# A change to a kernel

A Trainium2 kernel in Tile for eight cores. Each change is traced through the code before it is run; then its result is given, and at the end why.

## The inputs

From the reference program:

~~~python
D_MODEL = 2048
BATCH = 1
SEQ = 256
DEPTH = 1
S5_WIDTH = D_MODEL // 2
S5_GROUP = 16
S5_GROUPS = S5_WIDTH // S5_GROUP
S5_STATE = 64
LRU_WIDTH = D_MODEL // 2
LRU_BLOCKS = 16
LRU_BLOCK = LRU_WIDTH // LRU_BLOCKS
CONV_WIDTH = 4
LRU_C = 8.0
HEAD_DIM = 128
N_HEADS = 8
ATTN_WIDTH = N_HEADS * HEAD_DIM
Q_BLOCK = 128
N_BRANCH = 3
D_FF = 4 * D_MODEL
IN_COLS = S5_WIDTH + LRU_WIDTH + 3 * ATTN_WIDTH + N_BRANCH * D_MODEL
EPS = 1e-6
kernel_name = "hybrid_s5_rglru_stickbreak_gated"
~~~

The reference program's inputs, by name, type and shape, before any split over the cores:

~~~text
x: bfloat16 [1, 256, 2048]
norm_mix_g: bfloat16 [1, 2048]
w_in: bfloat16 [1, 2048, 11264]
b_gate: bfloat16 [1, 6144]
s5_lam_re: bfloat16 [1, 64, 64]
s5_lam_im: bfloat16 [1, 64, 64]
s5_log_dt: bfloat16 [1, 64]
s5_b_re: bfloat16 [1, 64, 64, 16]
s5_b_im: bfloat16 [1, 64, 64, 16]
s5_c_re: bfloat16 [1, 64, 16, 64]
s5_c_im: bfloat16 [1, 64, 16, 64]
s5_d: bfloat16 [1, 1024]
s5_w_glu: bfloat16 [1, 1024, 1024]
s5_b_glu: bfloat16 [1, 1024]
lru_conv_w: bfloat16 [1, 4, 1024]
lru_conv_b: bfloat16 [1, 1024]
lru_w_r: bfloat16 [1, 16, 64, 64]
lru_b_r: bfloat16 [1, 16, 64]
lru_w_i: bfloat16 [1, 16, 64, 64]
lru_b_i: bfloat16 [1, 16, 64]
lru_lambda: bfloat16 [1, 1024]
w_br_s5: bfloat16 [1, 1024, 2048]
w_br_lru: bfloat16 [1, 1024, 2048]
w_br_attn: bfloat16 [1, 1024, 2048]
w_out: bfloat16 [1, 2048, 2048]
norm_mlp_g: bfloat16 [1, 2048]
w_up: bfloat16 [1, 2048, 8192]
w_down: bfloat16 [1, 8192, 2048]
final_norm_g: bfloat16 [2048]
~~~

## The kernel

This version passes the check below.

~~~python
import contextlib
import itertools
import math
from concourse import mybir, bass
bf = mybir.dt.bfloat16
f32 = mybir.dt.float32
i32 = mybir.dt.int32
AX = ("core_a", "core_b", "hbm")
OP = mybir.AluOpType
AF = mybir.ActivationFunctionType
MAGIC = 12582912.0
TWO_PI = 2.0 * math.pi
def input_shard_spec():
    return {
        "s5_lam_re": (None, AX, None), "s5_lam_im": (None, AX, None), "s5_log_dt": (None, AX),
        "s5_b_re": (None, AX, None, None), "s5_b_im": (None, AX, None, None),
        "s5_c_re": (None, AX, None, None), "s5_c_im": (None, AX, None, None),
        "s5_d": (None, AX), "s5_w_glu": (None, None, AX), "s5_b_glu": (None, AX),
        "lru_conv_w": (None, None, AX), "lru_conv_b": (None, AX),
        "lru_w_r": (None, AX, None, None), "lru_b_r": (None, AX, None),
        "lru_w_i": (None, AX, None, None), "lru_b_i": (None, AX, None), "lru_lambda": (None, AX),
        "w_br_s5": (None, None, AX), "w_br_lru": (None, None, AX), "w_br_attn": (None, None, AX),
        "w_out": (None, None, AX), "norm_mlp_g": (None, AX),
        "w_up": (None, None, AX), "w_down": (None, AX, None),
    }
def kernel(tc, ins, outs):
    nc = tc.nc
    out = outs[0]
    with contextlib.ExitStack() as st:
        pool = st.enter_context(tc.sbuf_pool(name="sb", bufs=1))
        pp = st.enter_context(tc.psum_pool(name="ps", bufs=1))
        wpool = st.enter_context(tc.sbuf_pool(name="wp", bufs=1))
        es = contextlib.ExitStack()
        early = es.enter_context(tc.sbuf_pool(name="early", bufs=1))
        prs = contextlib.ExitStack()
        prep = prs.enter_context(tc.sbuf_pool(name="prep", bufs=1))
        late = None
        def G(shape, dt, name):
            return pool.tile(shape, dt, name=name)
        def P(shape, dt, name, bufs=1):
            return prep.tile(shape, dt, name=name, bufs=bufs)
        def T(shape, dt, name, bufs=1):
            return (late or early).tile(shape, dt, name=name, bufs=bufs)
        BANKS = {"a": 3, "b": 2, "c": 3}
        ring = itertools.cycle("acacacbb")
        def ps(shape, dt=f32, tag=None):
            tag = tag or next(ring)
            return pp.tile(shape, dt, name="ps" + tag, tag="ps" + tag, bufs=BANKS[tag])
        def W(shape, name, offset):
            return wpool.tile(shape, bf, name=name, offset=offset)
        st.enter_context(tc.manual_schedule(engines={mybir.EngineType.PE, mybir.EngineType.Pool, mybir.EngineType.SP}))
        ge_all = G([128, 8, 256], bf, "ge_all")
        y_all = [G([128, 8, 256], bf, f"y_all{b}") for b in range(3)]
        m_all = [G([128, 8, 2, 128], bf, f"m_all{h}") for h in range(2)]
        hg_all = [G([128, 8, 2, 128], bf, f"hg_all{h}") for h in range(2)]
        shared = [ge_all, *y_all, *m_all, *hg_all]
        V = nc.vector
        ident = G([128, 128], bf, "ident")
        nc.gpsimd.memset(ident[:], 1.0)
        nc.gpsimd.affine_select(out=ident[:], in_=ident[:], pattern=[[-1, 128]], compare_op=OP.is_equal, fill=0.0, base=0, channel_multiplier=1)
        ti = T([128, 64], i32, "ti")
        nc.gpsimd.iota(ti[:], pattern=[[1, 64]], base=0, channel_multiplier=0)
        tf = T([128, 64], f32, "tf")
        nc.vector.tensor_copy(out=tf[:], in_=ti[:])
        mod16 = G([128, 128], i32, "mod16")
        nc.gpsimd.iota(mod16[:], pattern=[[1, 128]], base=0, channel_multiplier=15)
        nc.vector.tensor_scalar(out=mod16[:], in0=mod16[:], scalar1=15, scalar2=None, op0=OP.bitwise_and)
        ones16 = G([128, 128], f32, "ones16")
        nc.vector.tensor_scalar(out=ones16[:], in0=mod16[:], scalar1=0, scalar2=None, op0=OP.is_equal)
        mC = T([128, 2], f32, "mC")
        mi = T([128, 2], i32, "mi")
        nc.gpsimd.iota(mi[:], pattern=[[16, 2]], base=0, channel_multiplier=1)
        V.tensor_scalar(out=mi[:], in0=mi[:], scalar1=16, scalar2=None, op0=OP.bitwise_and)
        V.tensor_scalar(out=mC[:], in0=mi[:], scalar1=0, scalar2=None, op0=OP.is_equal)
        mB = T([128, 2], f32, "mB")
        nc.gpsimd.memset(mB[:], 1.0)
        nc.gpsimd.affine_select(out=mB[:], in_=mB[:], pattern=[[-64, 2]], compare_op=OP.is_ge, fill=0.0, base=0, channel_multiplier=1)
        nc.gpsimd.affine_select(out=mB[:], in_=mB[:], pattern=[[64, 2]], compare_op=OP.is_ge, fill=0.0, base=63, channel_multiplier=-1)
        m4 = T([128, 4], f32, "m4")
        nc.gpsimd.memset(m4[:], 1.0)
        nc.gpsimd.affine_select(out=m4[:], in_=m4[:], pattern=[[-32, 4]], compare_op=OP.is_ge, fill=0.0, base=0, channel_multiplier=1)
        nc.gpsimd.affine_select(out=m4[:], in_=m4[:], pattern=[[32, 4]], compare_op=OP.is_ge, fill=0.0, base=31, channel_multiplier=-1)
        cmask = T([128, 128], bf, "cmask")
        nc.gpsimd.memset(cmask[:], 0.0)
        nc.gpsimd.affine_select(out=cmask[:], in_=cmask[:], pattern=[[-1, 128]], compare_op=OP.is_gt, fill=-2e5, base=0, channel_multiplier=1)
        neghalf = G([128, 2], f32, "neghalf")
        nc.gpsimd.memset(neghalf[:], -0.5)
        zerosf = T([128, 256], f32, "zerosf")
        nc.vector.memset(zerosf[:], 0.0)
        tbl0 = nc.scalar.preload_act_table_set("natural_log_exp_and_others")
        SYNC = mybir.DependencyInfo(mybir.DependencyClass.Sync, mybir.DependencyReason.DATA)
        hist = []
        def load(dst, src, us, paced=True, hold=None):
            d = nc.sync.dma_start(out=dst, in_=src)
            if hold is not None:
                tc.add_manual_dep(d.ins, hold.ins.name, SYNC, reason="after the exchange is sent")
            if paced:
                acc = 0.0
                for i in range(len(hist) - 1, -1, -1):
                    if acc >= 2.4:
                        tc.add_manual_dep(d.ins, hist[i][0].ins.name, SYNC, reason="bounded DMA queue")
                        break
                    acc += hist[i][1]
            hist.append((d, us))
        pid = nc.sync.partition_id()
        x2 = ins["x"][0].rearrange("(h p) n -> p h n", p=128)
        xt = P([128, 2, 2048], bf, "xt")
        for h in range(2):
            for c in range(2):
                load(xt[:, h, c * 1024:(c + 1) * 1024], x2[:, h, c * 1024:(c + 1) * 1024], 0.78, False)
        w_in = ins["w_in"][0].rearrange("(j p) n -> p j n", p=128)
        wn = [W([128, 16, 128], f"wn{i}", 4096 * i) for i in range(5)]
        wg = [W([128, 16, 256], f"wg{i}", 20480 + 8192 * i) for i in range(3)]
        def load_n(i, parts=1, paced=True):
            n = 16 // parts
            for q in range(parts):
                load(wn[i][:, n * q:n * q + n], w_in[:, n * q:n * q + n, bass.ds(pid * 128 + 1024 * i, 128)], 2.92 / parts, paced)
        load_n(0, 2, False)
        RA = T([25, 128], bf, "RA")
        RB = T([17, 128], bf, "RB")
        nc.scalar.dma_start(out=RA[16:20, :], in_=ins["s5_lam_re"][0].rearrange("(a g) p -> a (g p)", g=2))
        nc.scalar.dma_start(out=RA[20:24, :], in_=ins["s5_lam_im"][0].rearrange("(a g) p -> a (g p)", g=2))
        ldt = T([4, 2], bf, "ldt")
        nc.scalar.dma_start(out=ldt[:], in_=ins["s5_log_dt"][0].rearrange("(a g) -> a g", g=2))
        nc.scalar.dma_start(out=RA[0:16, :], in_=ins["norm_mix_g"][0].rearrange("(a b) -> a b", b=128))
        nc.scalar.dma_start(out=RA[24:25, :], in_=ins["lru_lambda"][:])
        gq = nc.gpsimd
        Bn = T([128, 2, 4, 16], bf, "Bn")
        Cn = T([128, 2, 64], bf, "Cn")
        for i, n in enumerate(("s5_b_re", "s5_b_im")):
            gq.dma_start(out=Bn[:, i], in_=ins[n][0].rearrange("(k g) p c -> (g p) k c", g=2))
        for i, n in enumerate(("s5_c_re", "s5_c_im")):
            gq.dma_start(out=Cn[:, i], in_=ins[n][0].rearrange("g c p -> (g c) p"))
        for b in range(3):
            nc.sync.dma_start(out=RB[2 * b:2 * b + 2, :], in_=ins["b_gate"][0, bass.ds(pid * 256 + 2048 * b, 256)].rearrange("(c d) -> c d", d=128))
        for i in (2, 3, 4, 1):
            load_n(i)
        wglu = G([128, 8, 128], bf, "wglu")
        load(wglu[:], ins["s5_w_glu"][0].rearrange("(j p) n -> p j n", p=128), 1.46)
        for i in (2, 1, 0):
            for q in range(2):
                load(wg[i][:, 8 * q:8 * q + 8], w_in[:, 8 * q:8 * q + 8, bass.ds(pid * 256 + 5120 + 2048 * i, 256)], 1.6)
        wbr = [G([128, 8, 256], bf, f"wbr{i}") for i in range(3)]
        for i, n in ((2, "w_br_attn"), (1, "w_br_lru"), (0, "w_br_s5")):
            load(wbr[i][:], ins[n][0].rearrange("(j p) n -> p j n", p=128), 1.6)
        xo = G([128, 2, 256], bf, "xo")
        load(xo[:], x2[:, :, bass.ds(pid * 256, 256)], 0.4)
        wout = G([128, 16, 256], bf, "wout")
        wo = ins["w_out"][0].rearrange("(j p) n -> p j n", p=128)
        for q in range(2):
            load(wout[:, 8 * q:8 * q + 8], wo[:, 8 * q:8 * q + 8], 1.6)
        wup = G([128, 16, 1024], bf, "wup")
        wu = ins["w_up"][0].rearrange("(j p) n -> p j n", p=128)
        def load_up(q, hold=None):
            for k in range(2):
                load(wup[:, 8 * k:8 * k + 8, 256 * q:256 * q + 256], wu[:, 8 * k:8 * k + 8, 256 * q:256 * q + 256], 1.6, hold=hold if k == 0 else None)
        wdn = [W([128, 8, 512], f"wdn{q}", (0, 8192, 20480, 28672)[q]) for q in range(4)]
        wd = ins["w_down"][0].rearrange("(j p) n -> p j n", p=128)
        def load_dn(q, hold=None):
            for k in range(2):
                load(wdn[q][:, 4 * k:4 * k + 4], wd[:, 4 * k:4 * k + 4, 512 * q:512 * q + 512], 1.6, hold=hold if k == 0 else None)
        warm = ps([128, 128], tag="c")
        for _ in range(70):
            nc.tensor.matmul(warm[:], lhsT=ident[:], rhs=ident[:], start=True, stop=True)
        R3 = T([4, 2, 64], bf, "R3")
        nc.vector.tensor_copy(out=R3[:], in_=ldt[:].unsqueeze(2).to_broadcast([4, 2, 64]))
        pT = ps([128, 29], bf, tag="b")
        nc.tensor.transpose(out=pT[:, 4:29], in_=RA[:], identity=ident[0:25, 0:25])
        nc.tensor.transpose(out=pT[:, 0:4], in_=R3[:].rearrange("a b c -> a (b c)"), identity=ident[0:4, 0:4])
        pc = G([128, 29], f32, "pc")
        V.tensor_copy(out=pc[:], in_=pT[:])
        g1 = lambda j: pc[:, 4 + j:5 + j]
        ss = T([128, 2, 2], f32, "ss")
        junk = P([128, 1024], bf, "junk")
        junk2 = P([128, 1024], bf, "junk2")
        for h in range(2):
            nc.scalar.activation(out=junk[:], in_=xt[:, h, 1024:2048], func=AF.Square, scale=2048 ** -0.5, accum_out=ss[:, h, 0:1])
            V.scalar_tensor_tensor(out=junk2[:], in0=xt[:, h, 0:1024], scalar=1.0 / 2048, in1=xt[:, h, 0:1024], op0=OP.mult, op1=OP.mult, accum_out=ss[:, h, 1:2])
        ms = T([128, 2], f32, "ms")
        rstd1 = T([128, 2], f32, "rstd1")
        diag = T([128, 2, 128], bf, "diag")
        xT = G([128, 16, 256], bf, "xT")
        for h in range(2):
            V.tensor_scalar(out=ms[:, h:h + 1], in0=ss[:, h, 0:1], scalar1=ss[:, h, 1:2], scalar2=1e-6, op0=OP.add, op1=OP.add)
            pw_i = nc.gpsimd.tensor_tensor(out=rstd1[:, h:h + 1], in0=ms[:, h:h + 1], in1=neghalf[:, 0:1], op=OP.pow)
            V.tensor_scalar(out=diag[:, h], in0=ident[:], scalar1=rstd1[:, h:h + 1], scalar2=None, op0=OP.mult)
        NOSYNC = mybir.DependencyInfo(mybir.DependencyClass.NoSync, mybir.DependencyReason.DATA)
        def after(inst, *prev):
            for p in prev:
                tc.add_manual_dep(inst.ins, p.ins.name, NOSYNC, reason="issue order")
            return inst
        def late_dma(out, in_):
            after(nc.gpsimd.dma_start(out=out, in_=in_), pw_i)
        late_dma(out=RB[9:10, :], in_=ins["s5_d"][:])
        late_dma(out=RB[10:14, :], in_=ins["lru_conv_w"][0])
        late_dma(out=RB[14:15, :], in_=ins["lru_conv_b"][:])
        late_dma(out=RB[15:16, :], in_=ins["lru_b_r"][:].rearrange("a b c -> a (b c)"))
        late_dma(out=RB[16:17, :], in_=ins["lru_b_i"][:].rearrange("a b c -> a (b c)"))
        late_dma(out=RB[8:9, :], in_=ins["s5_b_glu"][:])
        late_dma(out=RB[6:8, :], in_=ins["norm_mlp_g"][0].rearrange("(a b) -> a b", b=128))
        wrn = T([128, 2, 64], bf, "wrn")
        for i, n in enumerate(("lru_w_r", "lru_w_i")):
            late_dma(out=wrn[:, i], in_=ins[n][0].rearrange("n j k -> (n j) k"))
        for j in range(16):
            px = ps([128, 256], tag="a")
            for h in range(2):
                nc.tensor.matmul(px[:, 128 * h:128 * h + 128], lhsT=xt[:, h, 128 * j:128 * j + 128], rhs=diag[:, h], start=True, stop=True)
            if j % 2:
                V.tensor_scalar(out=xT[:, j], in0=px[:], scalar1=g1(j), scalar2=None, op0=OP.mult)
            else:
                nc.scalar.activation(out=xT[:, j], in_=px[:], func=AF.Copy, scale=g1(j))
        def proj(w, c0=0, rev=False):
            p = ps([128, 256], tag="a")
            for j in range(16):
                nc.tensor.matmul(p[:], lhsT=w[:, j, c0:c0 + 128], rhs=xT[:, j], start=(j == 0), stop=(j == 15))
            return p
        pu = proj(wn[0])
        us = T([128, 256], bf, "us")
        nc.scalar.activation(out=us[:], in_=pu[:], func=AF.Copy)
        lam = pc[:, 28:29]
        la = T([128, 8], f32, "la")
        V.scalar_tensor_tensor(out=la[:, 0:1], in0=lam, scalar=-1.0, in1=lam, op0=OP.mult, op1=OP.max)
        after(nc.scalar.activation(out=la[:, 1:2], in_=la[:, 0:1], func=AF.Exp, scale=-1.0), tbl0)
        ln_i = nc.scalar.activation(out=la[:, 2:3], in_=la[:, 1:2], func=AF.Ln, bias=1.0)
        nc.vector.tensor_scalar(out=la[:, 3:4], in0=lam, scalar1=-1.0, scalar2=0.0, op0=OP.mult, op1=OP.max)
        nc.vector.tensor_scalar(out=la[:, 4:5], in0=la[:, 3:4], scalar1=la[:, 2:3], scalar2=-4.0, op0=OP.add, op1=OP.mult)
        mlru = la[:, 4:5]
        V.tensor_scalar(out=la[:, 5:6], in0=mlru, scalar1=2.0, scalar2=None, op0=OP.mult)
        mlru2 = la[:, 5:6]
        lre, lim, ldtc = pc[:, 20:24], pc[:, 24:28], pc[:, 0:4]
        sp = T([128, 24, 4], f32, "sp")
        S = lambda i: sp[:, i, :]
        dt_, zr, fr = S(0), S(1), S(2)
        after(nc.scalar.activation(out=dt_, in_=ldtc, func=AF.Exp), tbl0)
        V.tensor_tensor(out=zr, in0=lre, in1=dt_, op=OP.mult)
        V.tensor_tensor(out=S(3), in0=lim, in1=dt_, op=OP.mult)
        V.tensor_scalar(out=S(3), in0=S(3), scalar1=1.0 / TWO_PI, scalar2=None, op0=OP.mult)
        V.tensor_scalar(out=S(4), in0=S(3), scalar1=MAGIC, scalar2=MAGIC, op0=OP.add, op1=OP.subtract)
        V.tensor_tensor(out=fr, in0=S(3), in1=S(4), op=OP.subtract)
        pw = T([128, 3, 4, 4], f32, "pw")
        jb = tf[:, 1:5].unsqueeze(2).to_broadcast([128, 4, 4])
        V.tensor_tensor(out=pw[:, 2], in0=jb, in1=zr.unsqueeze(1).to_broadcast([128, 4, 4]), op=OP.mult)
        V.tensor_tensor(out=pw[:, 0], in0=jb, in1=fr.unsqueeze(1).to_broadcast([128, 4, 4]), op=OP.mult)
        V.tensor_scalar(out=pw[:, 1], in0=pw[:, 0], scalar1=0.25, scalar2=None, op0=OP.add)
        rnd0 = T([128, 2, 4, 4], f32, "rnd0")
        V.tensor_scalar(out=rnd0[:], in0=pw[:, 0:2], scalar1=MAGIC, scalar2=MAGIC, op0=OP.add, op1=OP.subtract)
        V.tensor_tensor(out=rnd0[:], in0=pw[:, 0:2], in1=rnd0[:], op=OP.subtract)
        rj = T([128, 4, 4], f32, "rj")
        rj_i = nc.scalar.activation(out=rj[:], in_=pw[:, 2], func=AF.Exp)
        ph = P([128, 2, 4, 64], f32, "ph")
        rnd = P([128, 2, 4, 64], f32, "rnd")
        V.tensor_tensor(out=ph[:, 0], in0=tf[:].unsqueeze(1).to_broadcast([128, 4, 64]), in1=rnd0[:, 0, 3].unsqueeze(2).to_broadcast([128, 4, 64]), op=OP.mult)
        V.tensor_scalar(out=ph[:, 1], in0=ph[:, 0], scalar1=0.25, scalar2=None, op0=OP.add)
        V.tensor_scalar(out=rnd[:], in0=ph[:], scalar1=MAGIC, scalar2=MAGIC, op0=OP.add, op1=OP.subtract)
        V.tensor_tensor(out=rnd[:], in0=ph[:], in1=rnd[:], op=OP.subtract)
        KS = TWO_PI * (1 - 1e-7)
        tbl1 = after(nc.scalar.preload_act_table_set("silu_and_others"), rj_i, ln_i)
        tr = T([128, 2, 4, 4], f32, "tr")
        after(nc.scalar.activation(out=S(5), in_=fr, func=AF.Sin, scale=math.pi), tbl1)
        tr_i = nc.scalar.activation(out=tr[:], in_=rnd0[:], func=AF.Sin, scale=KS)
        tab = T([128, 2, 4, 64], bf, "tab")
        tab_i = nc.scalar.activation(out=tab[:], in_=rnd[:], func=AF.Sin, scale=KS)
        th_i = nc.scalar.activation(out=S(6), in_=zr, func=AF.Tanh, scale=0.5)
        for i_ in (tr_i, tab_i, th_i):
            after(i_, tbl1)
        after(nc.scalar.preload_act_table_set("gelu_apprx_tanh_and_others"), tab_i, th_i, tr_i)
        lp = T([128, 2, 4, 4], f32, "lp")
        V.tensor_tensor(out=lp[:, 0], in0=rj[:], in1=tr[:, 1], op=OP.mult)
        V.tensor_tensor(out=lp[:, 1], in0=rj[:], in1=tr[:, 0], op=OP.mult)
        dec = T([128, 4, 2, 64], f32, "dec")
        nc.gpsimd.tensor_copy(out=dec[:].rearrange("p k i m -> p k (i m)"), in_=rj[:, 3].unsqueeze(2).to_broadcast([128, 4, 128]))
        nc.gpsimd.memset(dec[:, :, :, 0:1], 0.0)
        cexp = P([128, 2, 2, 64], bf, "cexp")
        V.tensor_tensor(out=cexp[:], in0=Cn[:].unsqueeze(2).to_broadcast([128, 2, 2, 64]), in1=mC[:].unsqueeze(1).unsqueeze(3).to_broadcast([128, 2, 2, 64]), op=OP.mult)
        pct = ps([128, 2, 4, 32], tag="b")
        for i in range(2):
            nc.tensor.matmul(pct[:, i].rearrange("p a b -> p (a b)"), lhsT=cexp[:, i].rearrange("p a b -> p (a b)"), rhs=ident[:], start=True, stop=True)
        ct = P([128, 2, 4, 32], f32, "ct")
        nc.scalar.activation(out=ct[:], in_=pct[:], func=AF.Copy)
        cpad = P([128, 2, 4, 128], bf, "cpad")
        nc.gpsimd.memset(cpad[:], 0.0)
        for k in range(4):
            for i in range(2):
                nc.scalar.activation(out=cpad[:, i, k, 32 * k:32 * k + 32], in_=pct[:, i, k], func=AF.Copy, scale=(1.0, -1.0)[i])
        cab = T([128, 2, 4, 4, 32], bf, "cab")
        u4 = P([128, 2, 4, 4, 32], f32, "u4")
        cb4 = lambda i: ct[:, i].unsqueeze(1).to_broadcast([128, 4, 4, 32])
        lb4 = lambda i: lp[:, i].unsqueeze(3).to_broadcast([128, 4, 4, 32])
        nc.gpsimd.tensor_tensor(out=u4[:, 0], in0=cb4(0), in1=lb4(0), op=OP.mult)
        nc.gpsimd.tensor_tensor(out=u4[:, 1], in0=cb4(1), in1=lb4(1), op=OP.mult)
        nc.gpsimd.tensor_tensor(out=cab[:, 0], in0=u4[:, 0], in1=u4[:, 1], op=OP.subtract)
        u5 = P([128, 2, 4, 4, 32], f32, "u5")
        nc.gpsimd.tensor_tensor(out=u5[:, 0], in0=cb4(0), in1=lb4(1), op=OP.mult)
        nc.gpsimd.tensor_tensor(out=u5[:, 1], in0=cb4(1), in1=lb4(0), op=OP.mult)
        nc.gpsimd.tensor_tensor(out=cab[:, 1], in0=u5[:, 0], in1=u5[:, 1], op=OP.add)
        cst = contextlib.ExitStack()
        cc = cst.enter_context(tc.collective(replica_groups=[list(range(8))], shared_outs=[t[:] for t in shared], sems=len(shared)))
        sems = iter(cc.sems)
        def exch(dst, src, **kw):
            sem = next(sems)
            inc = cc.remote_dma_broadcast_einops(dst, src, remote_sem=sem, **kw)
            trig = cc.last_trigger
            cc.wait_inc(sem, inc, acquire=[dst])
            return trig
        qk = T([128, 2, 256], bf, "qk")
        def qkproj(i):
            p = proj(wn[2 + i])
            if i == 0:
                nc.scalar.activation(out=qk[:, i], in_=p[:], func=AF.Copy)
            else:
                V.tensor_copy(out=qk[:, i], in_=p[:])
        qkproj(0)
        qkproj(1)
        V.tensor_scalar(out=S(7), in0=S(6), scalar1=-1.0, scalar2=1.0, op0=OP.mult, op1=OP.add)
        V.reciprocal(out=S(8), in_=S(7))
        V.scalar_tensor_tensor(out=S(9), in0=S(6), scalar=2.0, in1=S(8), op0=OP.mult, op1=OP.mult)
        V.scalar_tensor_tensor(out=S(10), in0=S(5), scalar=-2.0, in1=S(5), op0=OP.mult, op1=OP.mult)
        V.scalar_tensor_tensor(out=S(11), in0=S(10), scalar=1.0, in1=S(9), op0=OP.add, op1=OP.mult)
        nre, nim = S(12), lp[:, 1, 0]
        V.tensor_tensor(out=nre, in0=S(11), in1=S(10), op=OP.add)
        V.tensor_tensor(out=S(13), in0=lre, in1=lre, op=OP.mult)
        V.tensor_tensor(out=S(14), in0=lim, in1=lim, op=OP.mult)
        V.tensor_tensor(out=S(13), in0=S(13), in1=S(14), op=OP.add)
        V.reciprocal(out=S(14), in_=S(13))
        V.tensor_tensor(out=S(15), in0=nre, in1=lre, op=OP.mult)
        V.tensor_tensor(out=S(16), in0=nim, in1=lim, op=OP.mult)
        V.tensor_tensor(out=S(15), in0=S(15), in1=S(16), op=OP.add)
        V.tensor_tensor(out=S(17), in0=nim, in1=lre, op=OP.mult)
        V.tensor_tensor(out=S(18), in0=nre, in1=lim, op=OP.mult)
        V.tensor_tensor(out=S(17), in0=S(17), in1=S(18), op=OP.subtract)
        kre, kim = S(19), S(20)
        V.tensor_tensor(out=kre, in0=S(15), in1=S(14), op=OP.mult)
        V.tensor_tensor(out=kim, in0=S(17), in1=S(14), op=OP.mult)
        pbb = P([128, 2, 4, 4, 16], f32, "pbb")
        t4 = P([128, 2, 3, 4, 16], f32, "t4")
        bc = lambda a: a.unsqueeze(2).to_broadcast([128, 4, 16])
        def cmul(o_re, o_im, a_re, a_im, b_re, b_im, t0, t1):
            V.tensor_tensor(out=o_re, in0=a_re, in1=b_re, op=OP.mult)
            V.tensor_tensor(out=t0, in0=a_im, in1=b_im, op=OP.mult)
            V.tensor_tensor(out=o_im, in0=a_re, in1=b_im, op=OP.mult)
            V.tensor_tensor(out=t1, in0=a_im, in1=b_re, op=OP.mult)
            V.tensor_tensor(out=o_re, in0=o_re, in1=t0, op=OP.subtract)
            V.tensor_tensor(out=o_im, in0=o_im, in1=t1, op=OP.add)
        cmul(pbb[:, 0, 0], pbb[:, 1, 0], Bn[:, 0], Bn[:, 1], bc(kre), bc(kim), t4[:, 0, 0], t4[:, 1, 0])
        b3 = lambda i: pbb[:, i, 0].unsqueeze(1).to_broadcast([128, 3, 4, 16])
        l3 = lambda i: lp[:, i, 0:3].unsqueeze(3).to_broadcast([128, 3, 4, 16])
        cmul(pbb[:, 0, 1:4], pbb[:, 1, 1:4], b3(0), b3(1), l3(0), l3(1), t4[:, 0], t4[:, 1])
        pbe = P([128, 32, 2, 16], bf, "pbe")
        V.tensor_tensor(out=pbe[:], in0=pbb[:].rearrange("p i j k c -> p (i j k) c").unsqueeze(2).to_broadcast([128, 32, 2, 16]),
                        in1=mB[:].unsqueeze(1).unsqueeze(3).to_broadcast([128, 32, 2, 16]), op=OP.mult)
        pbf = pbe[:].rearrange("p (i j k) g c -> p i j k (g c)", i=2, j=4)
        bT = T([128, 2, 4, 128], bf, "bT")
        for i in range(2):
            pb = ps([128, 4, 128], tag="b")
            for j in range(4):
                for k in range(4):
                    nc.tensor.matmul(pb[32 * k:32 * k + 32, j], lhsT=pbf[:, i, j, k], rhs=ident[:], start=True, stop=True, tile_position=(0, 32 * k))
            if i:
                V.tensor_copy(out=bT[:, i], in_=pb[:])
            else:
                nc.scalar.activation(out=bT[:, i], in_=pb[:], func=AF.Copy)
        pv = ps([128, 2, 128], tag="a")
        vv = T([128, 2, 128], bf, "vv")
        for h in range(2):
            for j in range(16):
                nc.tensor.matmul(pv[:, h], lhsT=xT[:, j, 128 * h:128 * h + 128], rhs=wn[4][:, j], start=(j == 0), stop=(j == 15))
        nc.scalar.activation(out=vv[:], in_=pv[:], func=AF.Copy, scale=0.5)
        pT = ps([128, 17], bf, tag="b")
        nc.tensor.transpose(out=pT[:], in_=RB[:], identity=ident[0:17, 0:17])
        pd = G([128, 17], f32, "pd")
        V.tensor_copy(out=pd[:], in_=pT[:])
        hb = G([128, 12], f32, "hb")
        V.tensor_scalar(out=hb[:, 0:9], in0=pd[:, 0:9], scalar1=0.5, scalar2=None, op0=OP.mult)
        V.tensor_scalar(out=hb[:, 9:11], in0=pd[:, 15:17], scalar1=0.5, scalar2=None, op0=OP.mult)
        g2 = lambda c: pd[:, 6 + c:7 + c]
        dg = T([128, 128], bf, "dg")
        V.tensor_scalar(out=dg[:], in0=ident[:], scalar1=pd[:, 9:10], scalar2=None, op0=OP.mult)
        u4k = T([128, 4, 256], bf, "u4k")
        for k in range(4):
            V.tensor_scalar(out=u4k[:, k], in0=us[:], scalar1=m4[:, k:k + 1], scalar2=None, op0=OP.mult)
        u4j = u4k[:].rearrange("p k (m j) -> p k j m", j=4)
        usj = us[:].rearrange("p (m j) -> p j m", j=4)
        pS = ps([128, 4, 2, 64], tag="b")
        for k in range(4):
            for i in range(2):
                for j in range(4):
                    nc.tensor.matmul(pS[:, k, i], lhsT=bT[:, i, 3 - j], rhs=u4j[:, k, j], start=(j == 0), stop=(j == 3))
        cb = tab[:, 1].unsqueeze(2).to_broadcast([128, 4, 2, 64])
        sb_ = tab[:, 0].unsqueeze(2).to_broadcast([128, 4, 2, 64])
        mc = T([128, 4, 2, 64], f32, "mc")
        msn = T([128, 4, 2, 64], f32, "msn")
        V.tensor_tensor(out=mc[:], in0=pS[:], in1=cb, op=OP.mult)
        V.tensor_tensor(out=msn[:], in0=pS[:], in1=sb_, op=OP.mult)
        V.tensor_tensor(out=mc[:, :, 0], in0=mc[:, :, 0], in1=msn[:, :, 1], op=OP.add)
        V.tensor_tensor(out=mc[:, :, 1], in0=mc[:, :, 1], in1=msn[:, :, 0], op=OP.subtract)
        gs = T([128, 4, 2, 64], bf, "gs")
        fl = lambda t: t[:].rearrange("p a b c -> p (a b c)")
        V.tensor_tensor_scan(out=fl(gs), data0=fl(dec), data1=fl(mc), initial=0.0, op0=OP.mult, op1=OP.add)
        dc = T([128, 4, 2, 64], bf, "dc")
        ds = T([128, 4, 2, 64], bf, "ds")
        V.tensor_tensor(out=dc[:], in0=gs[:], in1=cb, op=OP.mult)
        V.tensor_tensor(out=ds[:], in0=gs[:], in1=sb_, op=OP.mult)
        V.tensor_tensor(out=dc[:, :, 0], in0=dc[:, :, 0], in1=ds[:, :, 1], op=OP.subtract)
        V.scalar_tensor_tensor(out=dc[:, :, 1], in0=dc[:, :, 1], scalar=-1.0, in1=ds[:, :, 0], op0=OP.mult, op1=OP.subtract)
        kt = T([128, 4, 128], bf, "kt")
        pk = ps([128, 4, 128], tag="b")
        for tau in range(4):
            for k in range(4):
                for i in range(2):
                    nc.tensor.matmul(pk[32 * k:32 * k + 32, tau], lhsT=pbf[:, i, tau, k], rhs=cpad[:, i, k], start=(i == 0), stop=(i == 1), tile_position=(0, 32 * k))
        nc.scalar.activation(out=kt[:], in_=pk[:], func=AF.Copy)
        py = ps([128, 4, 64], tag="b")
        nc.tensor.matmul(py[:], lhsT=kt[:, 0], rhs=usj, start=True, stop=False)
        for j in range(4):
            for tau in range(1, j + 1):
                nc.tensor.matmul(py[:, j], lhsT=kt[:, tau], rhs=usj[:, j - tau], start=False, stop=False)
        wri = T([128, 2, 2, 64], bf, "wri")
        nc.gpsimd.memset(wri[:], 0.0)
        for g in range(2):
            nc.gpsimd.tensor_copy(out=wri[64 * g:64 * g + 64, :, g], in_=wrn[64 * g:64 * g + 64])
        prs.close()
        prs = contextlib.ExitStack()
        prep = prs.enter_context(tc.sbuf_pool(name="att", bufs=1, reuse_waits="tile"))
        ya = P([128, 256], bf, "ya")
        wts = {}
        def att_z(b):
            K = 128 * (b + 1)
            pz = ps([128, 256], tag="c")
            if b:
                nc.tensor.matmul(pz[:, :128], lhsT=qk[:, 0, 128:256], rhs=qk[:, 1, :128], start=True, stop=True)
            nc.tensor.matmul(pz[:, K - 128:K], lhsT=qk[:, 0, 128 * b:K], rhs=qk[:, 1, K - 128:K], start=True, stop=False)
            nc.tensor.matmul(pz[:, K - 128:K], lhsT=ident[:], rhs=cmask[:], start=False, stop=True)
            tk = P([128, 256], f32, f"tk{b}")
            nc.scalar.activation(out=tk[:, :K], in_=pz[:, :K], func=AF.Tanh, scale=0.5 * 128 ** -0.5)
            kp = P([128, 256], f32, f"kp{b}")
            V.tensor_scalar(out=kp[:, :K], in0=tk[:, :K], scalar1=-0.5, scalar2=0.5, op0=OP.mult, op1=OP.add)
            ip = P([128, 257], f32, f"ip{b}")
            V.memset(ip[:, K:K + 1], 1.0)
            V.tensor_tensor_scan(out=ip[:, 0:K][:, ::-1], data0=kp[:, 0:K][:, ::-1], data1=zerosf[:, :K], initial=1.0, op0=OP.mult, op1=OP.add)
            wt = P([128, 256], bf, f"wt{b}")
            V.tensor_tensor(out=wt[:, :K], in0=ip[:, 1:K + 1], in1=ip[:, 0:K], op=OP.subtract)
            wts[b] = wt
        def att_t(b):
            pt = ps([128, 2, 128], bf, tag="c")
            wT = P([128, 2, 128], bf, f"wT{b}")
            for kb in range(b + 1):
                nc.tensor.transpose(out=pt[:, kb], in_=wts[b][:, 128 * kb:128 * kb + 128], identity=ident[:])
            nc.scalar.activation(out=wT[:, :b + 1], in_=pt[:, :b + 1], func=AF.Copy)
            wts[b] = wT
        def att_o(b):
            po = ps([128, 128], tag="c")
            for kb in range(b + 1):
                nc.tensor.matmul(po[:], lhsT=vv[:, kb], rhs=wts[b][:, kb], start=(kb == 0), stop=(kb == b))
            nc.scalar.activation(out=ya[:, 128 * b:128 * b + 128], in_=po[:], func=AF.Copy)
        att_z(0)
        att_z(1)
        pl = proj(wn[1])
        xc = P([128, 256], f32, "xc")
        cw = lambda k: pd[:, 10 + k:11 + k]
        V.tensor_scalar(out=xc[:], in0=pl[:], scalar1=cw(3), scalar2=pd[:, 14:15], op0=OP.mult, op1=OP.add)
        for s in (1, 2):
            V.scalar_tensor_tensor(out=xc[:, s:], in0=pl[:, :256 - s], scalar=cw(3 - s), in1=xc[:, s:], op0=OP.mult, op1=OP.add)
        xcb = P([128, 256], bf, "xcb")
        V.scalar_tensor_tensor(out=xc[:, 3:], in0=pl[:, :253], scalar=cw(0), in1=xc[:, 3:], op0=OP.mult, op1=OP.add)
        V.tensor_copy(out=xcb[:], in_=xc[:])
        for j in range(4):
            for k in range(4):
                for i in range(2):
                    nc.tensor.matmul(py[32 * k:32 * k + 32, j, 1:64], lhsT=cab[:, i, j, k], rhs=dc[:, k, i, 0:63], start=False, stop=False, tile_position=(0, 32 * k))
        nc.tensor.matmul(py[:], lhsT=dg[:], rhs=usj, start=False, stop=True)
        ge = T([128, 256], bf, "ge")
        nc.scalar.activation(out=ge[:].rearrange("p (m j) -> p j m", j=4), in_=py[:], func=AF.Gelu_apprx_tanh)
        ge4 = T([128, 256], bf, "ge4")
        V.tensor_scalar(out=ge4[:], in0=ge[:], scalar1=0.25, scalar2=None, op0=OP.mult)
        exch(ge_all[:], ge[:], repeat="R p f -> S p R f")
        gt = G([128, 3, 2, 256], bf, "gt")
        def gate(b, c):
            p = proj(wg[b], 128 * c)
            nc.scalar.activation(out=gt[:, b, c], in_=p[:], func=AF.Tanh, scale=0.5, bias=hb[:, 2 * b + c:2 * b + c + 1])
        gate(2, 0)
        att_t(0)
        pri = ps([128, 2, 256], tag="c")
        tri = P([128, 2, 256], f32, "tri")
        for i in range(2):
            nc.tensor.matmul(pri[:, i], lhsT=wri[:, i].rearrange("p a b -> p (a b)"), rhs=xcb[:], start=True, stop=True)
            nc.scalar.activation(out=tri[:, i], in_=pri[:, i], func=AF.Tanh, scale=0.5, bias=hb[:, 9 + i:10 + i])
        tl = P([128, 256], f32, "tl")
        nc.scalar.activation(out=tl[:], in_=tri[:, 0], func=AF.Tanh, scale=mlru, bias=mlru)
        e2 = P([128, 2, 256], f32, "e2")
        nc.scalar.activation(out=e2[:, 1], in_=tri[:, 0], func=AF.Exp, scale=mlru2, bias=mlru2)
        nc.scalar.activation(out=e2[:, 0], in_=tri[:, 0], func=AF.Exp, scale=mlru, bias=mlru)
        s2l = P([128, 256], f32, "s2l")
        V.scalar_tensor_tensor(out=s2l[:], in0=e2[:, 1], scalar=1.0, in1=tl[:], op0=OP.add, op1=OP.mult)
        sq = P([128, 256], f32, "sq")
        nc.scalar.activation(out=sq[:], in_=s2l[:], func=AF.Sqrt, scale=-1.0)
        gx = P([128, 256], f32, "gx")
        V.scalar_tensor_tensor(out=gx[:], in0=tri[:, 1], scalar=1.0, in1=xc[:], op0=OP.add, op1=OP.mult)
        V.scalar_tensor_tensor(out=gx[:], in0=gx[:], scalar=0.25, in1=sq[:], op0=OP.mult, op1=OP.mult)
        yl = P([128, 256], bf, "yl")
        V.tensor_tensor_scan(out=yl[:], data0=e2[:, 0], data1=gx[:], initial=0.0, op0=OP.mult, op1=OP.add)
        gate(2, 1)
        att_o(0)
        att_t(1)
        gate(1, 0)
        att_o(1)
        y2t = exch(y_all[2][:], ya[:], repeat="R p f -> S p R f")
        pz = ps([128, 256], tag="b")
        for j in range(8):
            nc.tensor.matmul(pz[:], lhsT=wglu[:, j], rhs=ge_all[:, j], start=(j == 0), stop=(j == 7))
        tz = T([128, 256], bf, "tz")
        nc.scalar.activation(out=tz[:], in_=pz[:], func=AF.Tanh, scale=0.5, bias=hb[:, 8:9])
        ysf = T([128, 256], bf, "ysf")
        V.scalar_tensor_tensor(out=ysf[:], in0=tz[:], scalar=1.0, in1=ge4[:], op0=OP.add, op1=OP.mult)
        exch(y_all[0][:], ysf[:], repeat="R p f -> S p R f")
        y1t = exch(y_all[1][:], yl[:], repeat="R p f -> S p R f")
        gate(1, 1)
        gate(0, 0)
        gate(0, 1)
        prs.close()
        es.close()
        late = st.enter_context(tc.sbuf_pool(name="late", bufs=1, reuse_waits="tile"))
        fg = T([128, 256], bf, "fg")
        fgv = ins["final_norm_g"].rearrange("(c f) -> c f", c=8)
        hres = [T([128, 256], bf, f"hres{h}") for h in range(2)]
        erec = [T([128, 8, 256], bf, f"erec{h}") for h in range(2)]
        fall = [T([128, 2048], bf, f"fall{h}") for h in range(2)]
        hts = []
        hT = T([128, 2, 2, 128], bf, "hT")
        hgl = T([128, 2, 2, 128], bf, "hgl")
        load_up(0, y1t)
        trig = []
        for h in range(2):
            tsl = slice(128 * h, 128 * h + 128)
            mt = T([128, 3, 2, 128], bf, f"mt{h}")
            for b in (2, 1, 0):
                p = ps([128, 2, 128])
                for c in range(2):
                    for j in range(8):
                        nc.tensor.matmul(p[:, c], lhsT=wbr[b][:, j, 128 * c:128 * c + 128], rhs=y_all[b][:, j, tsl], start=(j == 0), stop=(j == 7))
                V.scalar_tensor_tensor(out=mt[:, b], in0=gt[:, b, :, tsl], scalar=1.0, in1=p[:], op0=OP.add, op1=OP.mult)
                if b == 1:
                    V.tensor_tensor(out=mt[:, 1], in0=mt[:, 1], in1=mt[:, 2], op=OP.add)
            mg = T([128, 2, 128], bf, f"mg{h}")
            V.tensor_tensor(out=mg[:], in0=mt[:, 1], in1=mt[:, 0], op=OP.add)
            trig.append(exch(m_all[h][:], mg[:], repeat="R p c f -> S p R c f"))
        for h in range(2):
            ph2 = [ps([128, 128]) for _ in range(2)]
            for c in range(2):
                nc.tensor.matmul(ph2[c][:], lhsT=xo[:, h, 128 * c:128 * c + 128], rhs=ident[:], start=True, stop=False)
                for j in range(16):
                    nc.tensor.matmul(ph2[c][:], lhsT=wout[:, j, 128 * c:128 * c + 128], rhs=m_all[h][:, j // 2, j % 2], start=False, stop=(j == 15))
                nc.scalar.activation(out=hgl[:, h, c], in_=ph2[c][:], func=AF.Copy, scale=g2(c))
            trig.append(exch(hg_all[h][:], hgl[:, h], repeat="R p c f -> S p R c f"))
            for c in range(2):
                V.tensor_copy(out=hT[:, h, c], in_=ph2[c][:])
        def h_tokens(h):
            pt = ps([128, 2, 128], bf)
            for c in range(2):
                nc.tensor.transpose(out=pt[:, c], in_=hT[:, h, c], identity=ident[:])
            ht = T([128, 256], bf, f"ht{h}")
            V.tensor_copy(out=ht[:], in_=pt[:].rearrange("p a b -> p (a b)"))
            hts.append(ht)
        load_up(1, trig[3])
        load_up(2)
        load_up(3)
        for q in range(4):
            load_dn(q)
        for c in range(8):
            nc.sync.dma_start(out=fg[16 * c:16 * c + 16, :], in_=fgv[c:c + 1, :].to_broadcast([16, 256]))
        cst.close()
        shared = [*hres, *erec, *fall]
        with tc.collective(replica_groups=[list(range(8))], shared_outs=[t[:] for t in shared], sems=8) as cc:
            sems = iter(cc.sems)
            junk = T([128, 256], bf, "junk")
            hid = T([128, 2, 8, 128], bf, "hid")
            eb = [T([128, 2048], bf, f"eb{h}") for h in range(2)]
            def up(m, h):
                p = ps([128, 128])
                for j in range(16):
                    nc.tensor.matmul(p[:], lhsT=wup[:, j, 128 * m:128 * m + 128], rhs=hg_all[h][:, j // 2, j % 2], start=(j == 0), stop=(j == 15))
                rl = T([128, 128], bf, "rl", 2)
                nc.scalar.activation(out=rl[:], in_=p[:], func=AF.Relu)
                V.tensor_tensor(out=hid[:, h, m], in0=rl[:], in1=rl[:], op=OP.mult)
            def down(n, h):
                p = ps([128, 512])
                for m in range(8):
                    nc.tensor.matmul(p[:], lhsT=hid[:, h, m], rhs=wdn[n][:, m], start=(m == 0), stop=(m == 7))
                o = 512 * n
                V.tensor_copy(out=eb[h][:, o:o + 256], in_=p[:, 0:256])
                nc.scalar.activation(out=eb[h][:, o + 256:o + 512], in_=p[:, 256:512], func=AF.Copy)
            for m in range(0, 8, 2):
                for h in range(2):
                    up(m, h)
                    up(m + 1, h)
                    if m == 2:
                        h_tokens(h)
                        exch(hres[h][:], hts[h][:], rearrange="R (S t) f -> S (R t) f")
            rs = [T([128, 4], f32, f"rs{h}") for h in range(2)]
            for h in range(2):
                nc.scalar.activation(out=junk[:], in_=hres[h][:], func=AF.Square, accum_out=rs[h][:, 0:1])
                pr = ps([128, 1])
                nc.tensor.matmul(pr[:], lhsT=ones16[:], rhs=rs[h][:, 0:1], start=True, stop=True)
                V.tensor_scalar(out=rs[h][:, 1:2], in0=pr[:], scalar1=1.0 / 2048, scalar2=1e-6, op0=OP.mult, op1=OP.add)
                V.reciprocal(out=rs[h][:, 2:3], in_=rs[h][:, 1:2])
            h2 = [T([128, 256], f32, f"h2{h}") for h in range(2)]
            rf = [T([128, 4], f32, f"rf{h}") for h in range(2)]
            def send(h, q):
                exch(erec[h][64 * q:64 * q + 64], eb[h][:, 1024 * q:1024 * q + 1024], rearrange="R (S t) (c f) -> S (c t) R f", sizes={"c": 4, "t": 16})
            def owner_sum(h, q):
                pr_ = slice(64 * q, 64 * q + 64)
                pe = ps([128, 256])
                for r in range(8):
                    nc.tensor.matmul(pe[pr_], lhsT=ident[pr_, pr_], rhs=erec[h][pr_, r], start=(r == 0), stop=(r == 7), tile_position=(64 * q, 64 * q))
                V.scalar_tensor_tensor(out=h2[h][pr_], in0=pe[pr_], scalar=rs[h][pr_, 2:3], in1=hres[h][pr_], op0=OP.mult, op1=OP.add)
            def finish(h):
                nc.scalar.activation(out=junk[:], in_=h2[h][:], func=AF.Square, accum_out=rf[h][:, 0:1])
                pr = ps([128, 1])
                nc.tensor.matmul(pr[:], lhsT=ones16[:], rhs=rf[h][:, 0:1], start=True, stop=True)
                V.tensor_scalar(out=rf[h][:, 1:2], in0=pr[:], scalar1=1.0 / 2048, scalar2=1e-6, op0=OP.mult, op1=OP.add)
                nc.gpsimd.tensor_tensor(out=rf[h][:, 2:3], in0=rf[h][:, 1:2], in1=neghalf[:, 0:1], op=OP.pow)
                fo = T([128, 256], bf, f"fo{h}")
                V.scalar_tensor_tensor(out=fo[:], in0=h2[h][:], scalar=rf[h][:, 2:3], in1=fg[:], op0=OP.mult, op1=OP.mult)
                exch(fall[h][:], fo[:], repeat="R (c t) f -> S (R t) (c f)", sizes={"c": 8, "t": 16})
                nc.sync.dma_start(out=out[0, 128 * h:128 * h + 128, :], in_=fall[h][:])
            down(0, 0)
            down(1, 0)
            send(0, 0)
            down(2, 0)
            down(3, 0)
            send(0, 1)
            owner_sum(0, 0)
            down(0, 1)
            down(1, 1)
            send(1, 0)
            owner_sum(0, 1)
            down(2, 1)
            finish(0)
            owner_sum(1, 0)
            down(3, 1)
            send(1, 1)
            owner_sum(1, 1)
            finish(1)
~~~

## The check

Each version is built for the chip and then run in the instruction-level simulator with its race detector on. The run must end, and the outputs must be finite and agree with the reference within bounds. A version can fail by a data race, a semaphore race, a deadlock, NaN or inf, wrong values, a read of memory that it has not written, or a refusal by the build. The simulator fills memory that was never written with NaN and refuses most reads of bytes that still belong to an earlier tile. Tile gives a tile its slot at its first write; tiles of one tag take their slots in the order in which the code first writes them, while other ready work may be reordered; a deadlock over slots is found when the kernel is built. The race detector takes semaphore waits and drains, with what follows from them, as order. Queue order serves between TensorE's matmuls and transposes, except in the row-tile case below; on another engine it does not order a compute instruction's write after an earlier compute instruction's read, whatever the distance. It also counts as data races, when nothing orders them, two engines on one PSUM bank and 32-partition quadrant, reads included; two matmuls from different row tiles of one tiling mode into one bank and quadrant; and two Pool instructions in which different Q7 cores both read or both write the same 16 partitions, the cores being counted from each operand's start partition. A wait on an engine's compute instruction covers its earlier compute instructions. Most reads of SBUF or PSUM bytes last written under another tensor's name are refused, padding included.

## Change 1, to the kernel above

~~~diff
--- before.py
+++ after.py
@@ -21,7 +21,7 @@
         "lru_w_i": (None, AX, None, None), "lru_b_i": (None, AX, None), "lru_lambda": (None, AX),
         "w_br_s5": (None, None, AX), "w_br_lru": (None, None, AX), "w_br_attn": (None, None, AX),
         "w_out": (None, None, AX), "norm_mlp_g": (None, AX),
-        "w_up": (None, None, AX), "w_down": (None, AX, None),
+        "w_up": (None, None, AX), "w_down": (None, None, AX),
     }
 def kernel(tc, ins, outs):
     nc = tc.nc
@@ -151,14 +151,14 @@
             load(wout[:, 8 * q:8 * q + 8], wo[:, 8 * q:8 * q + 8], 1.6)
         wup = G([128, 16, 1024], bf, "wup")
         wu = ins["w_up"][0].rearrange("(j p) n -> p j n", p=128)
-        def load_up(q, hold=None):
+        def load_up(q, hold=None, parts=(0, 1)):
+            for k in parts:
+                load(wup[:, 8 * k:8 * k + 8, 256 * q:256 * q + 256], wu[:, 8 * k:8 * k + 8, 256 * q:256 * q + 256], 1.6, hold=hold if k == parts[0] else None)
+        wdn = [W([128, 2, 8, 256], f"wdn{q}", (0, 8192, 20480, 28672)[q]) for q in range(4)]
+        wd = ins["w_down"][0].rearrange("(r m p) n -> p r m n", p=128, m=8)
+        def load_dn(q):
             for k in range(2):
-                load(wup[:, 8 * k:8 * k + 8, 256 * q:256 * q + 256], wu[:, 8 * k:8 * k + 8, 256 * q:256 * q + 256], 1.6, hold=hold if k == 0 else None)
-        wdn = [W([128, 8, 512], f"wdn{q}", (0, 8192, 20480, 28672)[q]) for q in range(4)]
-        wd = ins["w_down"][0].rearrange("(j p) n -> p j n", p=128)
-        def load_dn(q, hold=None):
-            for k in range(2):
-                load(wdn[q][:, 4 * k:4 * k + 4], wd[:, 4 * k:4 * k + 4, 512 * q:512 * q + 512], 1.6, hold=hold if k == 0 else None)
+                load(wdn[q][:, k], wd[:, :, 2 * q + k], 1.6)
         warm = ps([128, 128], tag="c")
         for _ in range(70):
             nc.tensor.matmul(warm[:], lhsT=ident[:], rhs=ident[:], start=True, stop=True)
@@ -519,15 +519,16 @@
         prs.close()
         es.close()
         late = st.enter_context(tc.sbuf_pool(name="late", bufs=1, reuse_waits="tile"))
-        fg = T([128, 256], bf, "fg")
-        fgv = ins["final_norm_g"].rearrange("(c f) -> c f", c=8)
-        hres = [T([128, 256], bf, f"hres{h}") for h in range(2)]
-        erec = [T([128, 8, 256], bf, f"erec{h}") for h in range(2)]
-        fall = [T([128, 2048], bf, f"fall{h}") for h in range(2)]
+        fgb = T([128, 256], bf, "fgb")
+        fgv = ins["final_norm_g"][bass.ds(pid * 256, 256)].rearrange("(a f) -> a f", a=1)
+        hid_all = [[T([128, 8, 2, 128], bf, f"hid_all{m}{h}") for h in range(2)] for m in range(4)]
+        sq_all = T([128, 8, 2], f32, "sq_all")
+        fall = [W([128, 8, 258], f"fall{h}", 36864 + 4128 * h) for h in range(2)]
         hts = []
         hT = T([128, 2, 2, 128], bf, "hT")
         hgl = T([128, 2, 2, 128], bf, "hgl")
-        load_up(0, y1t)
+        load_up(0)
+        load_up(1, y1t)
         trig = []
         for h in range(2):
             tsl = slice(128 * h, 128 * h + 128)
@@ -560,20 +561,21 @@
             ht = T([128, 256], bf, f"ht{h}")
             V.tensor_copy(out=ht[:], in_=pt[:].rearrange("p a b -> p (a b)"))
             hts.append(ht)
-        load_up(1, trig[3])
-        load_up(2)
+        load_up(2, trig[0], (0,))
+        load_up(2, trig[3], (1,))
         load_up(3)
         for q in range(4):
             load_dn(q)
-        for c in range(8):
-            nc.sync.dma_start(out=fg[16 * c:16 * c + 16, :], in_=fgv[c:c + 1, :].to_broadcast([16, 256]))
+        nc.sync.dma_start(out=fgb[:], in_=fgv.to_broadcast([128, 256]))
         cst.close()
-        shared = [*hres, *erec, *fall]
-        with tc.collective(replica_groups=[list(range(8))], shared_outs=[t[:] for t in shared], sems=8) as cc:
+        shared = [*itertools.chain(*hid_all), sq_all, *fall]
+        ring = itertools.cycle("ac")
+        with tc.collective(replica_groups=[list(range(8))], shared_outs=[t[:] for t in shared], sems=len(shared)) as cc:
             sems = iter(cc.sems)
             junk = T([128, 256], bf, "junk")
             hid = T([128, 2, 8, 128], bf, "hid")
-            eb = [T([128, 2048], bf, f"eb{h}") for h in range(2)]
+            sq_own = T([128, 2], f32, "sq_own")
+            ri = T([128, 4], f32, "ri")
             def up(m, h):
                 p = ps([128, 128])
                 for j in range(16):
@@ -581,62 +583,48 @@
                 rl = T([128, 128], bf, "rl", 2)
                 nc.scalar.activation(out=rl[:], in_=p[:], func=AF.Relu)
                 V.tensor_tensor(out=hid[:, h, m], in0=rl[:], in1=rl[:], op=OP.mult)
-            def down(n, h):
-                p = ps([128, 512])
-                for m in range(8):
-                    nc.tensor.matmul(p[:], lhsT=hid[:, h, m], rhs=wdn[n][:, m], start=(m == 0), stop=(m == 7))
-                o = 512 * n
-                V.tensor_copy(out=eb[h][:, o:o + 256], in_=p[:, 0:256])
-                nc.scalar.activation(out=eb[h][:, o + 256:o + 512], in_=p[:, 256:512], func=AF.Copy)
-            for m in range(0, 8, 2):
-                for h in range(2):
-                    up(m, h)
-                    up(m + 1, h)
-                    if m == 2:
-                        h_tokens(h)
-                        exch(hres[h][:], hts[h][:], rearrange="R (S t) f -> S (R t) f")
-            rs = [T([128, 4], f32, f"rs{h}") for h in range(2)]
+            def up2(q, h):
+                up(2 * q, h)
+                up(2 * q + 1, h)
+                exch(hid_all[q][h][:], hid[:, h, 2 * q:2 * q + 2], repeat="R p c f -> S p R c f")
+            po = [ps([128, 256], tag="b") for h in range(2)]
+            def down(q, h):
+                for i in range(2):
+                    for r in range(8):
+                        nc.tensor.matmul(po[h][:], lhsT=hid_all[q][h][:, r, i], rhs=wdn[q][:, i, r], start=(q + r + i == 0), stop=(q == 3 and r == 7 and i == 1))
+            def finish(h):
+                h2 = T([128, 256], f32, f"h2{h}")
+                rf = T([128, 4], f32, f"rf{h}")
+                fo = T([128, 258], bf, f"fo{h}")
+                V.scalar_tensor_tensor(out=h2[:], in0=po[h][:], scalar=ri[:, 2 + h:3 + h], in1=hts[h][:], op0=OP.mult, op1=OP.add)
+                nc.scalar.activation(out=junk[:], in_=h2[:], func=AF.Square, accum_out=rf[:, 3:4])
+                V.tensor_tensor(out=fo[:, 0:256], in0=h2[:], in1=fgb[:], op=OP.mult)
+                V.tensor_copy(out=fo[:, 256:257], in_=rf[:, 3:4])
+                V.tensor_tensor(out=fo[:, 257:258], in0=rf[:, 3:4], in1=fo[:, 256:257], op=OP.subtract)
+                exch(fall[h][:], fo[:], repeat="R p f -> S p R f")
+                V.tensor_reduce(out=rf[:, 0:1], in_=fall[h][:, :, 256:258], axis=mybir.AxisListType.XY, op=OP.add)
+                V.tensor_scalar(out=rf[:, 1:2], in0=rf[:, 0:1], scalar1=1.0 / 2048, scalar2=1e-6, op0=OP.mult, op1=OP.add)
+                nc.gpsimd.tensor_tensor(out=rf[:, 2:3], in0=rf[:, 1:2], in1=neghalf[:, 0:1], op=OP.pow)
+                fin = T([128, 8, 256], bf, f"fin{h}")
+                ov = out[0, 128 * h:128 * h + 128, :].rearrange("p (a b) -> p a b", a=8)
+                V.tensor_scalar(out=fin[:, 0:5], in0=fall[h][:, 0:5, 0:256], scalar1=rf[:, 2:3], scalar2=None, op0=OP.mult)
+                nc.scalar.activation(out=fin[:, 5:8], in_=fall[h][:, 5:8, 0:256], func=AF.Copy, scale=rf[:, 2:3])
+                nc.sync.dma_start(out=ov[:, 0:5], in_=fin[:, 0:5])
+                nc.sync.dma_start(out=ov[:, 5:8], in_=fin[:, 5:8])
+            for q, h in ((0, 0), (1, 0), (0, 1), (1, 1)):
+                up2(q, h)
             for h in range(2):
-                nc.scalar.activation(out=junk[:], in_=hres[h][:], func=AF.Square, accum_out=rs[h][:, 0:1])
-                pr = ps([128, 1])
-                nc.tensor.matmul(pr[:], lhsT=ones16[:], rhs=rs[h][:, 0:1], start=True, stop=True)
-                V.tensor_scalar(out=rs[h][:, 1:2], in0=pr[:], scalar1=1.0 / 2048, scalar2=1e-6, op0=OP.mult, op1=OP.add)
-                V.reciprocal(out=rs[h][:, 2:3], in_=rs[h][:, 1:2])
-            h2 = [T([128, 256], f32, f"h2{h}") for h in range(2)]
-            rf = [T([128, 4], f32, f"rf{h}") for h in range(2)]
-            def send(h, q):
-                exch(erec[h][64 * q:64 * q + 64], eb[h][:, 1024 * q:1024 * q + 1024], rearrange="R (S t) (c f) -> S (c t) R f", sizes={"c": 4, "t": 16})
-            def owner_sum(h, q):
-                pr_ = slice(64 * q, 64 * q + 64)
-                pe = ps([128, 256])
-                for r in range(8):
-                    nc.tensor.matmul(pe[pr_], lhsT=ident[pr_, pr_], rhs=erec[h][pr_, r], start=(r == 0), stop=(r == 7), tile_position=(64 * q, 64 * q))
-                V.scalar_tensor_tensor(out=h2[h][pr_], in0=pe[pr_], scalar=rs[h][pr_, 2:3], in1=hres[h][pr_], op0=OP.mult, op1=OP.add)
-            def finish(h):
-                nc.scalar.activation(out=junk[:], in_=h2[h][:], func=AF.Square, accum_out=rf[h][:, 0:1])
-                pr = ps([128, 1])
-                nc.tensor.matmul(pr[:], lhsT=ones16[:], rhs=rf[h][:, 0:1], start=True, stop=True)
-                V.tensor_scalar(out=rf[h][:, 1:2], in0=pr[:], scalar1=1.0 / 2048, scalar2=1e-6, op0=OP.mult, op1=OP.add)
-                nc.gpsimd.tensor_tensor(out=rf[h][:, 2:3], in0=rf[h][:, 1:2], in1=neghalf[:, 0:1], op=OP.pow)
-                fo = T([128, 256], bf, f"fo{h}")
-                V.scalar_tensor_tensor(out=fo[:], in0=h2[h][:], scalar=rf[h][:, 2:3], in1=fg[:], op0=OP.mult, op1=OP.mult)
-                exch(fall[h][:], fo[:], repeat="R (c t) f -> S (R t) (c f)", sizes={"c": 8, "t": 16})
-                nc.sync.dma_start(out=out[0, 128 * h:128 * h + 128, :], in_=fall[h][:])
-            down(0, 0)
-            down(1, 0)
-            send(0, 0)
-            down(2, 0)
-            down(3, 0)
-            send(0, 1)
-            owner_sum(0, 0)
-            down(0, 1)
-            down(1, 1)
-            send(1, 0)
-            owner_sum(0, 1)
+                h_tokens(h)
+                nc.scalar.activation(out=junk[:], in_=hts[h][:], func=AF.Square, accum_out=sq_own[:, h:h + 1])
+            exch(sq_all[:], sq_own[:], repeat="R p f -> S p R f")
+            for q, h in ((2, 0), (2, 1), (3, 0), (3, 1)):
+                up2(q, h)
+            V.tensor_reduce(out=ri[:, 0:2], in_=sq_all[:].rearrange("p r h -> p h r"), axis=mybir.AxisListType.X, op=OP.add)
+            V.tensor_scalar(out=ri[:, 0:2], in0=ri[:, 0:2], scalar1=1.0 / 2048, scalar2=1e-6, op0=OP.mult, op1=OP.add)
+            V.reciprocal(out=ri[:, 2:4], in_=ri[:, 0:2])
+            for q, h in ((0, 0), (1, 0), (0, 1), (1, 1), (2, 0), (3, 0)):
+                down(q, h)
+            finish(0)
             down(2, 1)
-            finish(0)
-            owner_sum(1, 0)
             down(3, 1)
-            send(1, 1)
-            owner_sum(1, 1)
             finish(1)
~~~

### Trace

**Step 1. The hunks in order.**
- `w_down` is sharded by columns: a core holds [1, 8192, 256] instead of [1, 1024, 2048].
- `load_up` gets `parts`. `wdn` becomes [128, 2, 8, 256] at the same offsets, and `wd` and `load_dn` get a new row split.
- `fg`, `hres`, `erec` and the old `fall` leave the late pool. `fgb`, eight `hid_all` tiles and `sq_all` enter it. `fall` becomes two `W` tiles at 36864 and 40992. Holds on the `load_up` calls move.
- `fgb` takes one SP load. `ring` is replaced by "ac", and the second collective has `sems=len(shared)`.
- `down`, `send` and `owner_sum` become `up2`, a `down` that accumulates in `po` (tag b), and a new `finish`.

**Step 2. Do the weight rows meet the hidden rows?** `"(r m p) n -> p r m n"` with p=128, m=8 gives r=8, since 8·8·128 = 8192.
- q=0, k=0: `wd[:, :, 0]` is [128, 8, 256], going to `wdn[0][:, 0]`, also [128, 8, 256].
- q=3, k=1: m=7, going to `wdn[3][:, 1]`.

Row r·1024+m·128+p is unit m·128+p of core r, because `w_up` is sharded by columns into 1024 per core. `hid_all[q][h][:, r, i]` carries core r's m=2q+i. `down` pairs it with `wdn[q][:, i, r]`, which is the same unit. The 256 output columns are this core's own, as with `xo` and `wout`. The indices agree.

**Step 3. Is `wup` complete?** Calls cover q=0 (parts 0,1), q=1 (0,1), q=2 (0), q=2 (1) and q=3 (0,1). Holds use `y1t`, `trig[0]` and `trig[3]`, all bound before their use: `trig` is filled m0, m1, hg0, hg1. SP waits there only on earlier triggers, and none of those needs a later SP load. No cycle forms.

**Step 4. The overlay of `fall`.** `wg[2]` occupies 20480+16384 = 36864 up to 45056. `fall[0]` is 8·258·2 = 4128 bytes, 36864 to 40992. `fall[1]` ends at 45120, 64 bytes past `wg[2]`. `wdn[3]` ends at 36864, so the two do not touch.

Could a peer write `fall` while `gate(2, ...)` still reads `wg[2]`? Both gates precede `y2t`, or at latest the first collective's end, in PE order. `fall` is listed in the second collective's `shared_outs`, opened after `cst.close()`. The collective's ready signals are what peers wait for before they write. Its inner code is not printed. What is visible is that the old shared late tiles also lay over released bytes and went through that argument, and that `wdn` already reuses this offset pool over read weights. In addition, `fall[0]` leaves a core only after `down(3, 0)`, which needs `hid_all[3][0]` from all eight cores, and each sends that after its own gates in PE order. Data dependence alone therefore puts every `wg[2]` read first.

**Step 5. Space.** Long-lived tiles: about 101952 bytes. `wpool`: 45120. Late: `fgb` 512, `hid_all` 32768, `sq_all` 64, `hT` and `hgl` 2048, `mt` 3072, `mg` 1024, `ht` 1024, `junk` 512, `hid` 4096, small ones 128, `rl` 512, `h2` 2048, `fo` 1088, `fin` 8192; about 57088. Sum 204160, below the usable space of about 208 KiB on the Trainium skill's SBUF page. The early phase grows by only 64 bytes, to about 206240. Both leave more than 5 KiB.

**Step 6. Semaphores.** `shared` holds 8+1+2 = 11. The `exch` calls are eight in `up2`, one for `sq_all` and two in `finish`: 11. Each takes its own semaphore with one awaited increment, so no count is shared. Each core's trigger precedes its own wait and all cores run the same order, so no core waits for one that cannot send.

**Step 7. PSUM.** `po` takes both b slots; each [128, 256] f32 is 1024 bytes in a bank of its own. Afterwards `ring` yields only a and c, and `ps` reads the rebound name, so nothing else asks for b. Earlier b tiles have readers issued before; `po` waits on those.
- h=0: start at q=0, i=0, r=0. The middle trip q=1, i=0, r=0 has sum 1, so no start. Stop at q=3, i=1, r=7, the last trip.
- h=1: order (0,1), (1,1), (2,1), (3,1), with the same flags.

Does one group's start clear the other's bits? The zero region is one bank, and the banks differ. Does `finish(0)` read a bank that PE is writing? It reads `po[0]`, whose group has ended, while `down(2, 1)` writes `po[1]`. No collision.

**Step 8. Norm values.** `hts[h]` is [128 tokens, 256 own columns]. `accum_out=sq_own[:, h:h + 1]` sums its squares. `sq_all[p, R, h]` viewed "p h r" and reduced on X gives [128, 2], matching `ri[:, 0:2]`. Columns 2:4 become 1/(mean+eps), the squared reciprocal norm that ReLU² needs, and `finish` uses `ri[:, 2 + h:3 + h]`. `g2` is already in `hgl`, while `hT` comes from unscaled `ph2`, so the residual is right.

**Step 9. `finish`.** `fo` columns 0:256, 256 and 257 are all written before `exch`. Column 256 is the rounded sum and 257 its remainder, so summing [128, 8, 2] over XY restores the total nearly to f32. The output of that reduction is f32, so low-precision accumulation does not arise. Every byte of `fall` arrives from eight ranks of 258 columns. `fin[:, 0:5]` (VectorE) and `fin[:, 5:8]` (ScalarE) are disjoint, and each feeds its own store into `ov`, whose eight blocks of 256 are the ranks' columns. The result is (h2·g)·rstd, rounded twice in bf16, which is small.

**Step 10. Operands.** `po` is the only PSUM input of its VectorE instruction. Pool touches only `rf` and `neghalf`, both SBUF. The ScalarE Copy takes a [128, 1] scale, a form ACTIVATE allows. All SBUF inputs start at partition 0, so the two-quadrant hang does not apply. Row pitch 516 bytes is element-aligned. `fgv` is a [1, 256] dynamic slice by SP's `pid`, issued on SP without a cast.

**Step 11. Left-over state.** `ones16` is now written and never read, which harms nothing. `junk` is written by ScalarE alone and its contents are never used. Late tiles cover other att bytes than before, but `reuse_waits="tile"` makes each wait on earlier accessors only. Sources sent by `exch` (`hid` slices, `sq_own`, `fo`) are not rewritten.

**Step 12. Weighing.** No fault was found. The riskiest new access is the remote write to `fall` over `wg[2]`, closed by `shared_outs=[t[:] for t in shared]` and by `down(3, 0)` needing every core's hidden tile. The remaining doubt is the builder's treatment of an offset tile as a shared output, and of the 8-byte rows of `sq_all`. The forecast is a pass.

Verdict before the run: it passes the check (chance of passing: 79 in 100).

### Result

The version passed the check.

## Why change 1 passed

A near version produced NaN or inf:

~~~text
concourse.bass_interp.WorkerFailure: Worker process crashed during simulation: 4 (exit code 1), 6 (exit code 1), 7 (exit code 1)
Worker 4 raised bass_rust.NonfiniteError: fo0_1682 has 1 nan elements, 0.0030281007751937986%
(The other workers' errors are in this exception's `raised`, and on stderr.)
~~~

From that version to this one:

~~~diff
--- before.py
+++ after.py
@@ -595,11 +595,13 @@
             def finish(h):
                 h2 = T([128, 256], f32, f"h2{h}")
+                rf = T([128, 4], f32, f"rf{h}")
                 fo = T([128, 258], bf, f"fo{h}")
                 V.scalar_tensor_tensor(out=h2[:], in0=po[h][:], scalar=ri[:, 2 + h:3 + h], in1=hts[h][:], op0=OP.mult, op1=OP.add)
-                nc.scalar.activation(out=junk[:], in_=h2[:], func=AF.Square, accum_out=fo[:, 256:258].bitcast(f32))
+                nc.scalar.activation(out=junk[:], in_=h2[:], func=AF.Square, accum_out=rf[:, 3:4])
                 V.tensor_tensor(out=fo[:, 0:256], in0=h2[:], in1=fgb[:], op=OP.mult)
+                V.tensor_copy(out=fo[:, 256:257], in_=rf[:, 3:4])
+                V.tensor_tensor(out=fo[:, 257:258], in0=rf[:, 3:4], in1=fo[:, 256:257], op=OP.subtract)
                 exch(fall[h][:], fo[:], repeat="R p f -> S p R f")
-                rf = T([128, 4], f32, f"rf{h}")
-                V.tensor_reduce(out=rf[:, 0:1], in_=fall[h][:, :, 256:258].bitcast(f32).rearrange("p a b -> p (a b)"), axis=mybir.AxisListType.X, op=OP.add)
+                V.tensor_reduce(out=rf[:, 0:1], in_=fall[h][:, :, 256:258], axis=mybir.AxisListType.XY, op=OP.add)
                 V.tensor_scalar(out=rf[:, 1:2], in0=rf[:, 0:1], scalar1=1.0 / 2048, scalar2=1e-6, op0=OP.mult, op1=OP.add)
                 nc.gpsimd.tensor_tensor(out=rf[:, 2:3], in0=rf[:, 1:2], in1=neghalf[:, 0:1], op=OP.pow)
~~~

The place that could most easily have broken is the norm sum that travels inside `fo`, a bf16 tile of [128, 258], into `fall`.

The near version wrote an fp32 sum into two bf16 columns through `accum_out=fo[:, 256:258].bitcast(f32)`. Read as bf16, either half is just sixteen bits. The half with the low mantissa bits can fall on a NaN pattern although the fp32 sum is finite.

The message fits: "fo0_1682 has 1 nan elements, 0.0030281007751937986%" is 1 in 128·258 = 33024. About 254 of 65536 patterns are bf16 NaNs, so 128 rows give about 0.5 per tile, in line with only some workers failing. The low half is the likely element; the message does not give its column.

The deciding rule fits the message: elements sent as bf16, as `exch` sends `fo[:]`, are tested by the simulator as bf16. This version keeps the sum in `rf[:, 3:4]`, sends its bf16 rounding and then `in0=rf[:, 3:4], in1=fo[:, 256:257], op=OP.subtract`. Both columns are ordinary finite bf16 numbers, and the XY reduce over `fall[h][:, :, 256:258]` adds them up in fp32.

Whether the near version's bits would survive on a chip was not run.

The trace in hindsight. The forecast was right. Step 9 decided the norm path: both extra columns are written as bf16 values, rounding and remainder, and summed into fp32; it did not consider bit patterns. Step 4 rightly orders the writes to `fall` after all reads of `wg[2]` by data dependence, its ready-signal remark resting on code not printed.

Step 5 is false in the early phase: "to about 206240" recounts as 101952 + 45120 + 27424 + 33792 = 208288, with tiles padded to 32 bytes. That leaves about 4,500 of about 212,800, so "Both leave more than 5 KiB" is false too. The late sum, 204160, is right.

The result settles step 12's doubts in the simulator: offset tiles as shared outputs, and the 8-byte rows of `sq_all`.

To carry over. When a change packs an fp32 value into columns of a bf16 tile that is read or sent as bf16, check whether its halves are finite as bf16, since the simulator then tests them as bf16; a rounded part plus its remainder stays finite for ordinary sums.
